# A change to a kernel

A Trainium2 kernel in Tile. Each change is traced through the code before it is run; then its result is given, and at the end why.

## The inputs

From the reference program:

~~~python
D_MODEL = 2048
BATCH = 1
SEQ = 256
DEPTH = 2
HEAD_DIM = 64
SGU_WIDTH = D_MODEL // 2
N_SGU_HEADS = SGU_WIDTH // HEAD_DIM
SGU_HEAD_DIM = SGU_WIDTH // N_SGU_HEADS
CHUNK = 128
ATTN_WIDTH = D_MODEL - SGU_WIDTH
N_Q_HEADS = ATTN_WIDTH // HEAD_DIM
N_KV_HEADS = 4
GROUP = N_Q_HEADS // N_KV_HEADS
WINDOW = 128
BLOCK = 128
NUM_BUCKETS = 32
MAX_DISTANCE = 128
IN_WIDTH = 2 * SGU_WIDTH + N_Q_HEADS * HEAD_DIM + 2 * N_KV_HEADS * HEAD_DIM
D_FF = -(-8 * D_MODEL // (3 * 256)) * 256
EPS = 1e-6
NEG_INF = -1e30
kernel_name = "hybrid_sgu_swa_sink_trunk"
_drawn_inputs = setup_inputs
def setup_inputs(seed: int = 0) -> dict:
    key = jax.random.key(seed)
    ks = jax.random.split(key, 20)
    f32 = jnp.float32
    nrm = lambda k, shape, sc: jax.random.normal(k, shape, f32) * sc
    gain = lambda k, shape: 1.0 + 0.02 * jax.random.normal(k, shape, f32)
    return {
        "x": jax.random.normal(ks[0], (BATCH, SEQ, D_MODEL), f32),
        "rel_bias": nrm(ks[1], (NUM_BUCKETS, N_Q_HEADS), 0.1),
        "norm1_g": gain(ks[2], (DEPTH, D_MODEL)),
        "w_in": nrm(ks[3], (DEPTH, D_MODEL, IN_WIDTH), D_MODEL ** -0.5),
        "sgu_norm_g": gain(ks[4], (DEPTH, N_SGU_HEADS, SGU_HEAD_DIM)),
        "sgu_w": nrm(ks[5], (DEPTH, N_SGU_HEADS, CHUNK, CHUNK), CHUNK ** -0.5),
        "sgu_b": gain(ks[6], (DEPTH, N_SGU_HEADS, CHUNK)),
        "q_norm_g": gain(ks[7], (DEPTH, HEAD_DIM)),
        "k_norm_g": gain(ks[8], (DEPTH, HEAD_DIM)),
        "sinks": nrm(ks[9], (DEPTH, N_Q_HEADS), 0.5),
        "out_norm_a": gain(ks[10], (DEPTH, SGU_WIDTH)),
        "out_norm_b": gain(ks[11], (DEPTH, ATTN_WIDTH)),
        "w_out": nrm(ks[12], (DEPTH, D_MODEL, D_MODEL), D_MODEL ** -0.5),
        "norm2_g": gain(ks[13], (DEPTH, D_MODEL)),
        "w_gate": nrm(ks[14], (DEPTH, D_MODEL, D_FF), D_MODEL ** -0.5),
        "w_up": nrm(ks[15], (DEPTH, D_MODEL, D_FF), D_MODEL ** -0.5),
        "w_down": nrm(ks[16], (DEPTH, D_FF, D_MODEL), D_FF ** -0.5),
    }
def setup_inputs(seed=0):
    import zlib
    import numpy as np
    out = dict(_drawn_inputs(seed))
    spreads = {}
    factors = {'sgu_norm_g': 7.437,
     'sgu_b': 4.959,
     'q_norm_g': 4.72,
     'k_norm_g': 4.646,
     'out_norm_a': 3.962,
     'out_norm_b': 3.755,
     'norm2_g': 3.852,
     'sinks': 5.55}
    for name, (base, spread) in spreads.items():
        noise = np.random.default_rng([zlib.crc32(name.encode()), seed]).standard_normal(out[name].shape)
        drawn = base * np.exp(spread * noise) if base else spread * noise
        out[name] = __import__('jax').numpy.asarray(drawn.astype(out[name].dtype))
    for name, factor in factors.items():
        out[name] = (out[name] * factor).astype(out[name].dtype)
    return out
~~~

## The kernel

This version passes the check below.

~~~python
import itertools
import math
from contextlib import ExitStack
import numpy as np
import concourse.bass as bass
import concourse.tile as tile
from concourse import mybir
from concourse.masks import make_identity
from concourse._compat import with_exitstack
F32 = mybir.dt.float32
F32R = mybir.dt.float32r
BF16 = mybir.dt.bfloat16
AF = mybir.ActivationFunctionType
ALU = mybir.AluOpType
AX = mybir.AxisListType
PSUM = bass.MemoryType.PSUM
P = 128
D = 2048
SEQ = 256
NTOK = SEQ // P
L = 2
HD = 64
NH = 16
NKV = 4
GRP = NH // NKV
WIN = 128
NBUCKET = 32
MAXDIST = 128
SW = 1024
DFF = 5632
NB = 512
KT = D // P
EPS = 1e-6
NEG = -1e30
NI = 3584 // NB
NFF = DFF // NB
ND = D // NB
S_BLOCKS = (1, 2, 3, 4, 5, 6, 7, 8, 9, 10)
GU_BLOCKS = tuple(b for b in range(NFF) if b not in S_BLOCKS)
CHUNK = (2, 3)
ACT_TILES = 8
HALVES = 30 * len(S_BLOCKS)
STD_UNITS = 8 * NFF + 16 * len(GU_BLOCKS)
TAIL = 16
WARM = 12
UNIT_AT = (7, 10, 13, 16, 20, 24)
KV_NORM = (13, 0)
Q_STEPS = 30
Q_FROM = 6
Q_UNITS = (18, 24)
Q1_AT = 6
SPATIAL_AT = ((5, 8), (6, 9))
U_AT = (((3, 6), (2, 3)), ((2, 6), (2, 3)))
END_AT = (((22, 26), (30, 32)), ((26, 28), (30, 32)))
C_G1 = 0
C_G2 = C_G1 + KT
C_GA = C_G2 + KT
C_GB = C_GA + KT // 2
C_SB = C_GB + KT // 2
C_SK = C_SB + NH
C_QG = C_SK + NH
C_KG = C_QG + 1
C_L = C_KG + 1
@with_exitstack
def trunk(ctx, tc, x, xt, w_in, w_q, w_out, w_gate, w_up, w_down, sgu_w, sgu_g, consts,
          band, out):
    nc = tc.nc
    cp = ctx.enter_context(tc.tile_pool(name="cp", bufs=1))
    wp = ctx.enter_context(tc.tile_pool(name="wp", bufs=1))
    tp = ctx.enter_context(tc.tile_pool(name="tp", bufs=8))
    zp = ctx.enter_context(tc.tile_pool(name="zp", bufs=8))
    ap = ctx.enter_context(tc.tile_pool(name="ap", bufs=2))
    sp = ctx.enter_context(tc.tile_pool(name="sp", bufs=4))
    pa = ctx.enter_context(tc.tile_pool(name="pa", bufs=5, space=PSUM))
    pd = ctx.enter_context(tc.tile_pool(name="pd", bufs=2, space=PSUM))
    pm = ctx.enter_context(tc.tile_pool(name="pm", bufs=1, space=PSUM))
    def f(t):
        return t.bitcast(F32)
    def raw_load(src, parts=1):
        raw = wp.tile([P, 2, NB], F32, tag="raw", name="raw", bufs=7)
        n = 2 // parts
        for i in range(parts):
            nc.sync.dma_start(raw[:, i * n : (i + 1) * n, :], src[:, i * n : (i + 1) * n, :])
        return raw
    def split2(raw):
        wh = wp.tile([P, 2, NB], F32R, tag="wh", name="wh", bufs=5)
        wl = wp.tile([P, 2, NB], F32R, tag="wl", name="wl", bufs=4)
        step = 2 if clock[0] > 1 else 1
        for j in range(0, 2, step):
            src = raw[:, j : j + step, :]
            nc.scalar.copy(wh[:, j : j + step, :], src)
            nc.vector.tensor_tensor(
                wl[:, j : j + step, :], src, f(wh[:, j : j + step, :]), ALU.subtract
            )
        return wh, wl
    clock = [0]
    serial = itertools.count()
    pending = []
    def later(delay, fn):
        pending.append((clock[0] + delay, next(serial), fn))
    def tick(w=1.0):
        clock[0] += w
        due = sorted((e for e in pending if e[0] <= clock[0]), key=lambda e: e[:2])
        pending[:] = [e for e in pending if e[0] > clock[0]]
        for e in due:
            e[2]()
    def new_acc(pool=pa, tag="acc"):
        return [pool.tile([P, NB], F32, tag=tag, name=f"{tag}{t}") for t in range(NTOK)]
    turns = itertools.count()
    solo = [False]
    def small_ps(shape, name):
        if solo[0]:
            return pm.tile(shape, F32, tag="sm", name=name)
        pool, tag = ((pm, "sm"), (pd, "dacc"), (pd, "dacc"), (pa, "acc"))[next(turns) % 4]
        return pool.tile(shape, F32, tag=tag, name=name)
    def mm3(acc, ah, al, wh, wl, first, last, again=False):
        nc.tensor.matmul(acc, ah, wh, start=first, stop=False, skip_group_check=again)
        nc.tensor.matmul(acc, ah, wl, start=False, stop=False, skip_group_check=again)
        nc.tensor.matmul(acc, al, wh, start=False, stop=last, skip_group_check=again)
    def unit(src, acts, acc, first, last, again=False):
        raw = raw_load(src, 2 if clock[0] < 4 else 1)
        wh, wl = split2(raw)
        for j in range(2):
            act, aj = acts[j]
            for t in range(NTOK):
                ts = slice(t * P, (t + 1) * P)
                mm3(
                    acc[t], act[:, 0, aj, ts], act[:, 1, aj, ts], wh[:, j, :], wl[:, j, :],
                    first and j == 0, last and j == 1, again,
                )
        tick()
    def product(srcs, pairs):
        acc = new_acc(pd, "dacc") if solo[0] else new_acc()
        n = len(srcs)
        for i, src in enumerate(srcs):
            unit(src, [(pairs[i], 0), (pairs[i], 1)], acc, i == 0, i == n - 1)
            yield
        return acc
    def run(steps, each=lambda: None):
        while True:
            try:
                next(steps)
            except StopIteration as e:
                return e.value
            each()
    cst = cp.tile([P, L, C_L], F32, tag="cst", name="cst")
    nc.sync.dma_start(cst, consts)
    junk = zp.tile([P, NB], BF16, tag="z", name="junk")
    nc.vector.memset(junk, 1.0)
    heat = small_ps([P, NB], "heat")
    for i in range(WARM):
        nc.tensor.matmul(heat, junk[:, :P], junk, start=i == 0, stop=i == WARM - 1)
    mhalf = cp.tile([P, 16], F32, tag="mhalf", name="mhalf")
    nc.vector.memset(mhalf, -0.5)
    tab = cp.tile([P, 16], F32, tag="tab", name="tab")
    nc.scalar.copy(tab, mhalf)
    ident = cp.tile([P, P], F32, tag="ident", name="ident")
    make_identity(nc, ident)
    def small(shape, name):
        return sp.tile(shape, F32, tag=name, name=name)
    anchor = [None]
    def inv_rms(ss, n, width):
        ms = small([P, n], f"ms{n}")
        nc.vector.tensor_scalar(ms, ss, 1.0 / width, EPS, ALU.mult, ALU.add)
        r = small([P, n], f"ir{n}")
        anchor[0] = nc.gpsimd.tensor_tensor(r, ms, mhalf[:, :n], ALU.pow)
        return r
    def split_gain(ps, lay, col, tag):
        pair = tp.tile([P, 2, 2, SEQ], F32R, tag=tag, name=tag)
        for j in range(2):
            g = cst[:, lay, col + j : col + j + 1]
            nc.scalar.activation(pair[:, 0, j, :], ps[:, j, :], AF.Copy, scale=g)
            nc.vector.scalar_tensor_tensor(
                pair[:, 1, j, :], ps[:, j, :], g, f(pair[:, 0, j, :]), ALU.mult, ALU.subtract
            )
        return pair
    def transpose_pair(blocks, ps=None):
        ps = small_ps([P, 2, SEQ], "ps_t") if ps is None else ps
        for j in range(2):
            for t in range(NTOK):
                nc.tensor.transpose(
                    ps[:, j, t * P : (t + 1) * P], blocks[t][:, j * P : (j + 1) * P], ident
                )
        return ps
    def sum_sq(dst, src):
        void = zp.tile([P, NB], BF16, tag="z", name="void")
        nc.scalar.activation(void[:, : src.free_size()], src, AF.Square, accum_out=dst)
    def finish_rms(ss, width):
        tot = small([P, NTOK], "tot")
        nc.vector.tensor_reduce(tot, ss, AX.X, ALU.add)
        r = inv_rms(tot, NTOK, width)
        return [r[:, t : t + 1] for t in range(NTOK)]
    def head_inv(zs, n, then):
        sqs = []
        for z in zs:
            sq = zp.tile([P, NB], F32, tag="z", name="sq")
            nc.scalar.activation(sq[:, : n * HD], z, AF.Square)
            sqs.append(sq)
        def power():
            ss = small([P, NTOK * n], f"hs{n}")
            for t, sq in enumerate(sqs):
                nc.vector.tensor_reduce(
                    ss[:, t * n : (t + 1) * n],
                    sq[:, : n * HD].rearrange("p (h d) -> p h d", d=HD), AX.X, ALU.add,
                )
            r = inv_rms(ss, NTOK * n, HD)
            later(1.5, lambda: then([r[:, t * n : (t + 1) * n] for t in range(NTOK)]))
        later(1, power)
    def bc(a, n):
        return a.unsqueeze(2).to_broadcast([P, a.shape[1], n])
    xres = cp.tile([P, NTOK, D], F32, tag="xres", name="xres")
    pairs1 = []
    ss1 = small([P, NTOK, ND], "ss4")
    def gained(ps, lay, col):
        g = zp.tile([P, 2, SEQ], F32, tag="z", name="g")
        for j in range(2):
            nc.scalar.activation(
                g[:, j, :], ps[:, j, :], AF.Copy, scale=cst[:, lay, col + j : col + j + 1]
            )
        return g
    def extend(g, pool, tag):
        q = g.rearrange("p j (t c) -> p (j t) c", t=NTOK)
        e = zp.tile([P, 4, P], F32, tag="z", name="e")
        nc.vector.tensor_tensor(
            e[:, 0:2, :], q[:, 0::3, :], q[:, 1:2, :].to_broadcast([P, 2, P]), ALU.subtract
        )
        nc.vector.scalar_tensor_tensor(
            e[:, 2, :], e[:, 0, :], -1.0, q[:, 3, :], ALU.mult, ALU.subtract
        )
        nc.vector.scalar_tensor_tensor(
            e[:, 3, :], e[:, 2, :], -1.0, q[:, 2, :], ALU.mult, ALU.subtract
        )
        x = pool.tile([P, 2, 4, P], F32R, tag=tag, name="ext", bufs=8)
        nc.scalar.copy(x[:, 0], e)
        nc.vector.tensor_tensor(x[:, 1], e, f(x[:, 0]), ALU.subtract)
        return x
    def combine(ps, lay, col, ext):
        g = gained(ps, lay, col)
        pair = tp.tile([P, 2, 2, SEQ], F32R, tag="hT", name="hT")
        nc.scalar.copy(pair[:, 0], g)
        nc.vector.tensor_tensor(pair[:, 1], g, f(pair[:, 0]), ALU.subtract)
        ext.append(extend(g, ap, "big"))
        return pair
    def seven(src, pairs, ext, out, end=lambda sg: None):
        bank = [pa.tile([P, NB], F32, tag="acc", name=f"m{i}") for i in range(5)]
        def s_unit(raw, m, i, op, first, last):
            wh, wl = split2(raw)
            for j in range(2):
                ah, al = (op(2 * i + j, h) for h in range(2))
                mm3(
                    bank[m], ah, al, wh[:, j, :], wl[:, j, :], first and j == 0,
                    last and j == 1, m in (0, 2),
                )
            tick(0.5)
        def a_op(k, t):
            return lambda p, h: pairs[p][:, h, k, t * P : (t + 1) * P]
        def e_op(n):
            return lambda p, h: ext[p][:, h, n, :]
        kept = []
        for i in range(4):
            b11 = raw_load(src(0, 0, i))
            b12 = raw_load(src(0, 1, i))
            b22 = raw_load(src(1, 1, i))
            t2 = ap.tile([P, 2, NB], F32, tag="spt", name="t2", bufs=4)
            first, last = i == 0, i == 3
            s_unit(b11, 0, i, a_op(0, 0), first, last)
            yield
            nc.vector.tensor_tensor(b11, b11, b12, ALU.add)
            nc.vector.tensor_tensor(t2, b11, b22, ALU.add)
            s_unit(b11, 1, i, e_op(1), first, last)
            yield
            nc.vector.tensor_tensor(b12, b12, b22, ALU.add)
            s_unit(t2, 3, i, e_op(2), first, last)
            nc.gpsimd.dma_start(t2, src(1, 0, i), accum_op=ALU.add)
            yield
            s_unit(b22, 4, i, e_op(3), first, last)
            yield
            s_unit(b12, 2, i, e_op(0), first, last)
            yield
            kept.append(t2)
        m0, c12, c21, c22 = (
            zp.tile([P, NB], F32, tag="z", name=v) for v in ("m0", "c12", "c21", "c22")
        )
        nc.scalar.copy(m0, bank[0])
        nc.vector.tensor_tensor(m0, bank[3], m0, ALU.add)
        yield
        def add(out, x, y):
            nc.vector.tensor_tensor(out, x, y, ALU.add)
        steps = {
            0: lambda: add(c21, bank[2], m0),
            1: lambda: (nc.scalar.copy(bank[2], c21), add(c12, bank[1], m0)),
            2: lambda: (add(c22, bank[1], c21), add(c12, bank[4], c12)),
            5: lambda: out(0, bank[0], m0, c12),
        }
        for i in range(8):
            if i < 4:
                s_unit(raw_load(src(1, 0, i)), 0, i, a_op(1, 0), False, i == 3)
            else:
                s_unit(kept[i - 4], 2, i - 4, a_op(1, 1), False, i == 7)
            yield
            steps.get(i, lambda: None)()
        later(1, lambda: out(1, bank[2], c21, c22))
        end([m0, c21])
        yield
    def q_product(lay, pairs, ext):
        q = {"k": 0}
        q["steps"] = seven(
            lambda r, c, i: w_q[lay, c, i, r], pairs, ext, lambda *a: q["out"](*a)
        )
        return q
    def q_to(q, share):
        while q["k"] < min(share, 1) * Q_STEPS:
            solo[0] = True
            next(q["steps"])
            q["k"] += 1
            solo[0] = q["k"] < Q_STEPS
    ext1 = []
    def first_pair(p, pairs=pairs1, ext=ext1):
        xr = zp.tile([P, 2, SEQ], F32, tag="z", name="xr")
        nc.sync.dma_start(xr, xt[:, 2 * p : 2 * p + 2, :])
        pairs.append(split_gain(xr, 0, C_G1 + 2 * p, "hT"))
        later(1.5, lambda: ext.append(extend(gained(xr, 0, C_G1 + 2 * p), tp, "aT")))
    def load_x(t, h, ss=ss1):
        c = slice(h * D // 2, (h + 1) * D // 2)
        nc.sync.dma_start(xres[:, t, c], x[t * P : (t + 1) * P, c])
        for n in range(2 * h, 2 * h + 2):
            sum_sq(ss[:, t, n : n + 1], xres[:, t, n * NB : (n + 1) * NB])
    for p in range(2):
        first_pair(p)
    for p in range(2, KT // 2):
        later(p - 1, lambda p=p: first_pair(p))
    for i in range(2 * NTOK):
        later(8 + 3 * i, lambda i=i: load_x(i // 2, i % 2))
    now_q = q_product(0, pairs1, ext1)
    for lay in range(L):
        layer = {}
        def begin(lay=lay, layer=layer, ss1=ss1):
            layer["rstd1"] = finish_rms(ss1, D)
            nsink = small([P, NH], "nsink")
            nc.vector.tensor_scalar(nsink, cst[:, lay, C_SK : C_SK + NH], -1.0, None, ALU.mult)
            layer["nsink"] = nsink
            nr = small([P, NTOK], "nr")
            layer["nrstd1"] = [nr[:, t : t + 1] for t in range(NTOK)]
            for t in range(NTOK):
                nc.vector.tensor_scalar(
                    layer["nrstd1"][t], layer["rstd1"][t], -1.0, None, ALU.mult
                )
        zkv = []
        kT = zp.tile([P, 2, SEQ], F32, tag="z", name="kT")
        def kv_norm(acc, lay=lay, layer=layer, zkv=zkv, kT=kT):
            kd = []
            zz = ap.tile([P, NTOK, NB], F32, tag="big", name="zkv", bufs=8)
            for t in range(NTOK):
                zkv.append(zz[:, t])
                if lay > 0:
                    nc.scalar.activation(zz[:, t], acc[t], AF.Copy, scale=layer["rstd1"][t])
                else:
                    nc.scalar.copy(zz[:, t], acc[t])
            def scaled(inv):
                for t in range(NTOK):
                    k = zp.tile([P, NKV, HD], F32, tag="z", name="k")
                    kin = zkv[t][:, : NKV * HD].rearrange("p (h d) -> p h d", d=HD)
                    nc.vector.tensor_tensor(k, kin, bc(inv[t], HD), ALU.mult)
                    kd.append(k.rearrange("p h d -> p (h d)"))
            def to_T():
                ps = transpose_pair(kd)
                nc.scalar.activation(kT, ps, AF.Copy, scale=cst[:, lay, C_KG : C_KG + 1])
            def norm():
                if lay == 0:
                    for t in range(NTOK):
                        nc.scalar.mul(zkv[t], zkv[t], layer["rstd1"][t])
                head_inv([z[:, : NKV * HD] for z in zkv], NKV, scaled)
                later(5, to_T)
            later(KV_NORM[lay], norm)
        qT = [
            ap.tile([P, 4, SEQ], F32, tag="big", name=f"qT{b}", bufs=8) for b in range(2)
        ]
        qz = ([], [])
        def q_out(t, psum, z, c, layer=layer, qz=qz):
            nc.scalar.activation(z, psum, AF.Copy, scale=layer["rstd1"][t])
            qz[0].append(z)
            qz[1].append(c)
        def q_norm(b, lay=lay, layer=layer, qT=qT, qz=qz):
            qn = qz[b]
            if b == 1:
                for t in range(NTOK):
                    nc.scalar.mul(qn[t], qn[t], layer["nrstd1"][t])
            def scaled(inv):
                for t in range(NTOK):
                    z3 = qn[t].rearrange("p (h d) -> p h d", d=HD)
                    nc.vector.tensor_tensor(z3, z3, bc(inv[t], HD), ALU.mult)
            head_inv(qn, 8, scaled)
            def to_T(c):
                ps = transpose_pair([qn[t][:, 2 * c * P : (2 * c + 2) * P] for t in range(NTOK)])
                nc.scalar.activation(
                    qT[b][:, 2 * c : 2 * c + 2, :], ps, AF.Copy,
                    scale=cst[:, lay, C_QG : C_QG + 1],
                )
            for c in range(2):
                later(3 + 2 * c, lambda c=c: to_T(c))
        ssb = small([P, NTOK, 2], "ssb")
        ob = {}
        bias = {}
        pairs_b = [None] * NKV
        def load_bias(g, bias=bias):
            bt = ap.tile([P, GRP, SEQ], F32, tag="big", name="bias", bufs=8)
            nc.gpsimd.dma_start(bt, band[g])
            bias[g] = bt
        def attend(gp, t, i0, n, zkv=zkv, kT=kT, qT=qT, ob=ob, bias=bias, layer=layer):
            nk = (t + 1) * P
            nh = 2 * n
            isl = slice(i0, i0 + n)
            nsink = layer["nsink"].rearrange("p (g i) -> p g i", i=GRP)[:, 2 * gp : 2 * gp + 2, isl]
            s = ap.tile([P, 2, n, nk], F32, tag="spt", name="s", bufs=4)
            ps = [small_ps([P, n, nk], f"ps_s{r}") for r in range(2)]
            for i in range(n):
                for r in range(2):
                    rows = slice(HD * r, HD * r + HD)
                    nc.tensor.matmul(
                        ps[r][:, i, :], qT[gp][rows, i0 + i, t * P : (t + 1) * P], kT[rows, gp, :nk],
                        start=True, stop=True,
                    )
            for r in range(2):
                nc.vector.scalar_tensor_tensor(
                    s[:, r], ps[r], 1.0 / math.sqrt(HD), bias[2 * gp + r][:, isl, SEQ - nk :],
                    ALU.mult, ALU.add,
                )
            def row(name):
                return small([P, 2 * GRP], name)[:, :nh].rearrange("p (r i) -> p r i", r=2)
            m, nm, es, den, rden = (row(v) for v in ("m", "nm", "es", "den", "rden"))
            nc.vector.tensor_reduce(m, s, AX.X, ALU.max)
            nc.vector.scalar_tensor_tensor(nm, m, -1.0, nsink, ALU.mult, ALU.min)
            nc.vector.tensor_tensor(es, nm, nsink, ALU.subtract)
            def exps():
                for r in range(2):
                    for i in range(n):
                        nc.scalar.activation(
                            s[:, r, i], s[:, r, i], AF.Exp, bias=nm[:, r, i : i + 1],
                            accum_out=den[:, r, i : i + 1],
                        )
                nc.scalar.activation(es, es, AF.Exp)
            s8 = s.rearrange("p r i (b k) -> p (r i b) k", k=P)
            pts = []
            def turn():
                pt = ap.tile([P, 8, P], F32, tag="spt", name="pt", bufs=4)
                pts.append(pt)
                for half in range(2):
                    pst = small_ps([P, 4, P], "ps_p")
                    for i in range(4):
                        nc.tensor.transpose(pst[:, i, :], s8[:, 4 * half + i, :], ident)
                    nc.scalar.copy(pt[:, 4 * half : 4 * half + 4], pst)
            def weigh():
                pt = pts[0]
                nc.vector.tensor_tensor(rden, den, es, ALU.add)
                nc.vector.reciprocal(rden, rden)
                pv = small_ps([P, 2, n, HD], "ps_v")
                for r in range(2):
                    cols = slice((NKV + 2 * gp + r) * HD, (NKV + 2 * gp + r + 1) * HD)
                    for i in range(n):
                        for b in range(t + 1):
                            nc.tensor.matmul(
                                pv[:, r, i], pt[:, (r * n + i) * (t + 1) + b, :], zkv[b][:, cols],
                                start=b == 0, stop=b == t,
                            )
                if (gp, t) not in ob:
                    ob[gp, t] = zp.tile([P, NB], F32, tag="z", name="ob")
                o4 = ob[gp, t].rearrange("p (r i d) -> p r i d", r=2, d=HD)[:, :, isl]
                nc.vector.tensor_tensor(
                    o4, pv, rden.unsqueeze(3).to_broadcast([P, 2, n, HD]), ALU.mult
                )
            later(1, exps)
            later(2.95, turn)
            later(5, weigh)
        def attend_end(gp, r, lay=lay, ob=ob, ssb=ssb, pairs_b=pairs_b):
            if r == 0:
                for t in range(NTOK):
                    sum_sq(ssb[:, t, gp : gp + 1], ob[gp, t])
            g = 2 * gp + r
            ps = transpose_pair([ob[gp, t][:, r * 2 * P : (r + 1) * 2 * P] for t in range(NTOK)])
            pairs_b[g] = split_gain(ps, lay, C_GB + 2 * g, "aT")
        gate = {}
        def v_gate(b, acc, lay=lay, layer=layer, gate=gate):
            wm = ap.tile([P, 8, P], F32, tag="big", name="wm", bufs=8)
            with tc.issue_after(layer["anchor"].ins):
                nc.gpsimd.dma_start(wm, sgu_w[lay, :, 8 * b : 8 * b + 8, :])
            nc.gpsimd.affine_select(
                out=wm, in_=wm, pattern=[[0, 8], [1, P]], compare_op=ALU.is_ge, fill=0.0,
                base=0, channel_multiplier=-1,
            )
            gb = zp.tile([P, NB], F32, tag="z", name="gb")
            nc.gpsimd.dma_start(gb, sgu_g[lay, b * NB : (b + 1) * NB].partition_broadcast(P))
            v = ap.tile([P, NTOK, NB], F32, tag="big", name="v", bufs=8)
            vh = v.rearrange("p c (h d) -> p h c d", d=HD)
            gate[b] = v
            def spatial(half):
                hs = slice(4 * half, 4 * half + 4)
                ps = small_ps([P, 4, NTOK, HD], "ps_g")
                for h in range(4):
                    nc.tensor.matmul(
                        ps[:, h], wm[:, 4 * half + h, :], vh[:, 4 * half + h],
                        start=True, stop=True,
                    )
                sb = cst[:, lay, C_SB + 8 * b + 4 * half : C_SB + 8 * b + 4 * half + 4]
                for t in range(NTOK):
                    nc.vector.tensor_tensor(vh[:, hs, t], ps[:, :, t], bc(sb, HD), ALU.add)
            for t in range(NTOK):
                nc.scalar.activation(v[:, t], acc[t], AF.Gelu, scale=layer["rstd1"][t])
            def scaled(inv):
                for t in range(NTOK):
                    v3 = v[:, t].rearrange("p (h d) -> p h d", d=HD)
                    nc.vector.tensor_tensor(v3, v3, bc(inv[t], HD), ALU.mult)
                    nc.vector.tensor_tensor(v[:, t], v[:, t], gb, ALU.mult)
            head_inv([v[:, t] for t in range(NTOK)], 8, scaled)
            for half in range(2):
                later(SPATIAL_AT[lay][half], lambda half=half: spatial(half))
        ssa = small([P, NTOK, 2], "ssa")
        pairs_a = []
        def u_gated(b, acc, lay=lay, layer=layer, gate=gate, ssa=ssa, pairs_a=pairs_a):
            us = []
            for t in range(NTOK):
                u = zp.tile([P, NB], F32, tag="z", name="u")
                nc.scalar.activation(u, acc[t], AF.Gelu, scale=layer["rstd1"][t])
                us.append(u)
            def gated():
                for t, u in enumerate(us):
                    nc.vector.tensor_tensor(u, u, gate[b][:, t], ALU.mult)
            def squares():
                for t, u in enumerate(us):
                    sum_sq(ssa[:, t, b : b + 1], u)
            later(1, gated)
            later(2, squares)
            def to_T(c):
                ps = transpose_pair([us[t][:, 2 * c * P : (2 * c + 2) * P] for t in range(NTOK)])
                pairs_a.append(split_gain(ps, lay, C_GA + 4 * b + 2 * c, "aT"))
            for c in range(2):
                later(U_AT[lay][b][c], lambda c=c: to_T(c))
        def norm_block(n, ss, pairs, lay, col, ext=None):
            def to_T(c):
                lo = n * NB + 2 * c * P
                ps = pm.tile([P, 2, SEQ], F32, tag="sm", name="ps_n")
                transpose_pair([xres[:, t, lo : lo + 2 * P] for t in range(NTOK)], ps)
                at = col + 4 * n + 2 * c
                pairs.append(
                    split_gain(ps, lay, at, "hT") if ext is None else combine(ps, lay, at, ext)
                )
            for c in range(2):
                later(2 + c, lambda c=c: to_T(c))
            for t in range(NTOK):
                sum_sq(ss[:, t, n : n + 1], xres[:, t, n * NB : (n + 1) * NB])
        def block(nb, lay=lay, pairs=pairs1):
            return product([w_in[lay, nb, c] for c in range(KT // 2)], pairs)
        now_q["out"] = q_out
        count = [ND * 2 if lay > 0 else -Q_FROM]
        def with_q(q=now_q, count=count, lay=lay):
            count[0] += 1
            if count[0] > 0:
                q_to(q, count[0] / Q_UNITS[lay])
        later(1 if lay > 0 else 21, begin)
        kv_norm(run(block(4), with_q))
        acc = run(block(2), with_q)
        layer["anchor"] = anchor[0]
        v_gate(0, acc)
        if lay == 0:
            v_gate(1, run(block(3), with_q))
        later(1, lambda q_norm=q_norm: q_norm(0))
        later(Q1_AT, lambda q_norm=q_norm: q_norm(1))
        for g in range(2):
            load_bias(g)
        units = [(gp, t, i0, n) for gp in range(2) for t, i0, n in ((0, 0, GRP), (1, 0, 2), (1, 2, 2))]
        for i, (gp, t, i0, n) in enumerate(units):
            at = UNIT_AT[i]
            later(at, lambda gp=gp, t=t, i0=i0, n=n, attend=attend: attend(gp, t, i0, n))
            if i == 2:
                for g in range(2, NKV):
                    later(at, lambda g=g, load_bias=load_bias: load_bias(g))
        for gp in range(2):
            for r in range(2):
                later(END_AT[lay][gp][r], lambda gp=gp, r=r, attend_end=attend_end: attend_end(gp, r))
        rstds = {}
        def finish_mixed(kind, ss, rstds=rstds):
            rstds[kind] = finish_rms(ss, SW)
        later(END_AT[lay][1][0] + 1, lambda ssb=ssb, finish_mixed=finish_mixed: finish_mixed("b", ssb))
        if lay > 0:
            v_gate(1, run(block(3)))
        for b in range(2):
            u_gated(b, run(block(b)))
        later(3, lambda ssa=ssa, finish_mixed=finish_mixed: finish_mixed("a", ssa))
        ss2 = small([P, NTOK, ND], "ss4")
        pairs2 = []
        ext2 = []
        def part(kind, n, rstds=rstds):
            pairs, base = (pairs_b, NKV) if kind == "b" else (pairs_a, 0)
            acc = new_acc()
            for c in range(NKV):
                unit(w_out[lay, n, base + c], [(pairs[c], 0), (pairs[c], 1)], acc, c == 0, c == NKV - 1)
                yield
            for t in range(NTOK):
                xs = xres[:, t, n * NB : (n + 1) * NB]
                nc.vector.scalar_tensor_tensor(
                    xs, acc[t], rstds[kind][t], xs, ALU.mult, ALU.add
                )
        early = [part("a", n) for n in range(2)]
        for p in early:
            next(p)
            next(p)
        for p in early:
            run(p)
        for n in range(2, ND):
            run(part("a", n))
        for n in range(ND):
            run(part("b", n))
            norm_block(n, ss2, pairs2, lay, C_G2, ext2)
        rstd2 = finish_rms(ss2, D)
        nr = small([P, NTOK], "nr")
        nrstd2 = [nr[:, t : t + 1] for t in range(NTOK)]
        def negate(rstd2=rstd2, nrstd2=nrstd2):
            for t in range(NTOK):
                nc.vector.tensor_scalar(nrstd2[t], rstd2[t], -1.0, None, ALU.mult)
        later(2, negate)
        ss1 = small([P, NTOK, ND], "ss4")
        pairs1 = []
        ext1 = []
        final_out = lay == L - 1
        pairs_f = {}
        def act_T(b, c, sg, pairs_f=pairs_f):
            ps = pm.tile([P, 2, SEQ], F32, tag="sm", name="ps_f")
            transpose_pair([sg[t][:, 2 * c * P : (2 * c + 2) * P] for t in range(NTOK)], ps)
            pair = tp.tile([P, 2, 2, SEQ], F32R, tag="aT", name="aT")
            nc.scalar.copy(pair[:, 0], ps)
            nc.vector.tensor_tensor(pair[:, 1], ps, f(pair[:, 0]), ALU.subtract)
            pairs_f.setdefault(b, []).append(pair)
        held = []
        live = [0]
        def release(live=live, held=held, act_T=act_T):
            while held and live[0] < ACT_TILES:
                live[0] += 1
                act_T(*held.pop(0))
        def act_later(b, sg, held=held, release=release):
            for c in range(2):
                def ready(c=c):
                    held.append((b, c, sg))
                    release()
                later(2 + c, ready)
        def gated(t, psum, sg, c, rstd2=rstd2, nrstd2=nrstd2):
            nc.scalar.activation(sg, psum, AF.Silu, scale=rstd2[t])
            nc.vector.scalar_tensor_tensor(sg, c, nrstd2[t], sg, ALU.mult, ALU.mult)
        def s_block(b, lay=lay, pairs2=pairs2, ext2=ext2, gated=gated, act_later=act_later):
            return seven(
                lambda r, c, i: (w_gate, w_up)[c][lay, b, i, r], pairs2, ext2, gated,
                lambda sg: act_later(b, sg),
            )
        seven_done = [False]
        def s_stream(s_block=s_block):
            for b in S_BLOCKS:
                yield from s_block(b)
        seeds = []
        left = [NFF]
        def even(b, w, lay=lay, pairs2=pairs2):
            acc = new_acc(pd, "dacc")
            for i in range(4):
                for q in range(2):
                    acts = [(pairs2[2 * i + j], q) for j in range(2)]
                    unit(w[lay, b, i, q], acts, acc, i == 0 and q == 0, i == 3 and q == 1)
                    yield True
            return acc
        def gate_up(b, even=even, act_later=act_later, seeds=seeds, left=left):
            acc = yield from even(b, w_gate)
            sg = []
            for t in range(NTOK):
                s = zp.tile([P, NB], F32, tag="z", name="sg")
                nc.scalar.activation(s, acc[t], AF.Silu, scale=rstd2[t])
                sg.append(s)
            acc = yield from even(b, w_up)
            for t in range(NTOK):
                nc.vector.scalar_tensor_tensor(
                    sg[t], acc[t], rstd2[t], sg[t], ALU.mult, ALU.mult
                )
                later(1.5 + 0.5 * t, lambda t=t: left[0] < NFF or seeds[0](0, t))
            act_later(b, sg)
        accs = {}
        full = {}
        def seed(n, t, accs=accs, final_out=final_out, seven_done=seven_done):
            if (n, t) not in accs:
                on_pa = seven_done[0] and (final_out or n == 1)
                pool, tag = (pa, "acc") if on_pa else (pd, "dacc")
                accs[n, t] = pool.tile([P, NB], F32, tag=tag, name=f"{tag}{t}")
                nc.scalar.copy(accs[n, t], xres[:, t, n * NB : (n + 1) * NB])
        seeds.append(seed)
        def flush(t, full=full):
            if t in full:
                full.pop(t)()
        def turn_over(t, token, nxt, full=full, flush=flush, seed=seed):
            if full.get(t) is token:
                flush(t)
                if nxt is not None:
                    seed(nxt, t)
        def down(blocks, lay=lay, pairs_f=pairs_f, norm_block=norm_block, ss1=ss1, pairs1=pairs1, ext1=ext1, left=left, live=live, release=release, accs=accs, full=full, seed=seed, flush=flush, turn_over=turn_over):
            left[0] -= len(blocks)
            final = left[0] == 0
            last = final and lay == L - 1
            def out_of(n, t, acc):
                parts = 2 if last and n == ND - 1 else 1
                w = NB // parts
                for i in range(parts):
                    cs = slice(n * NB + i * w, n * NB + (i + 1) * w)
                    xs = xres[:, t, cs]
                    nc.scalar.copy(xs, acc[:, i * w : (i + 1) * w])
                    if last:
                        nc.sync.dma_start(out[t * P : (t + 1) * P, cs], xs)
                if t == NTOK - 1 and final and lay < L - 1:
                    norm_block(n, ss1, pairs1, lay + 1, C_G1, ext1)
            for n in range(ND):
                for t in range(NTOK):
                    if seven_done[0] and (last or n == 1):
                        seed(n, t)
                        flush(t)
                    else:
                        flush(t)
                        seed(n, t)
                if seven_done[0] and n < (ND - 1 if last else 2):
                    for t in range(NTOK):
                        seed(n + 1, t)
                acc = [accs.pop((n, t)) for t in range(NTOK)]
                for k, b in enumerate(blocks):
                    for c in range(2):
                        pair = pairs_f[b][c]
                        unit(
                            w_down[lay, b, n, c], [(pair, 0), (pair, 1)], acc,
                            False, k == len(blocks) - 1 and c == 1, True,
                        )
                        if n == ND - 1:
                            live[0] -= 1
                            release()
                        yield True
                end = final and n == ND - 1
                for t in range(NTOK):
                    token = lambda n=n, t=t, acc=acc: out_of(n, t, acc[t])
                    full[t] = token
                    if end:
                        flush(t)
                    else:
                        nxt = (n + 1) % ND
                        later(1 + 0.5 * t, lambda t=t, token=token, nxt=nxt: turn_over(t, token, nxt))
        def std_stream(gate_up=gate_up, down=down, pairs_f=pairs_f, left=left):
            gus = list(GU_BLOCKS)
            downed = set()
            while left[0]:
                full = [b for b in sorted(pairs_f) if len(pairs_f[b]) == 2 and b not in downed]
                rest = left[0] == len(full)
                if len(full) >= (CHUNK[0] if downed else 1) or rest:
                    blocks = full[: CHUNK[1]]
                    downed.update(blocks)
                    yield from down(blocks)
                elif gus:
                    yield from gate_up(gus.pop(0))
                else:
                    yield False
        other = std_stream()
        done = 0
        for k, _ in enumerate(s_stream()):
            while done * HALVES < (k + 1) * (STD_UNITS - TAIL) and next(other, False):
                done += 1
        seven_done[0] = True
        if lay < L - 1:
            now_q = q_product(lay + 1, pairs1, ext1)
        done = -2 * ND
        for went in other:
            if not went:
                tick()
                continue
            done += 1
            if lay < L - 1 and done > 0:
                q_to(now_q, done / Q_UNITS[1])
def _bucket(dist):
    n = np.maximum(dist, 0)
    exact = NBUCKET // 2
    nf = np.maximum(n, 1).astype(np.float32)
    large = exact + (
        np.log(nf / np.float32(exact)) / np.float32(math.log(MAXDIST / exact))
        * np.float32(NBUCKET - exact)
    ).astype(np.int32)
    return np.where(n < exact, n, np.minimum(large, NBUCKET - 1))
def _blocks(w):
    l, k, n = w.shape
    return np.ascontiguousarray(
        w.reshape(l, k // (2 * P), 2, P, n // NB, NB).transpose(0, 4, 1, 3, 2, 5)
    )
def _parities(w):
    l, k, n = w.shape
    return w.reshape(l, k // (4 * P), 2, 2, P, n // NB, NB).transpose(0, 5, 1, 3, 4, 2, 6)
def _cols(g):
    return g.reshape(-1, P).T
def kernel(**inputs):
    import concourse.bacc as bacc
    from concourse.bass_utils import run_bass_kernel_spmd
    a = {k: np.asarray(v) for k, v in inputs.items()}
    x = a["x"].reshape(SEQ, D)
    xt = x.T.reshape(KT, P, SEQ).transpose(1, 0, 2)
    consts = np.concatenate(
        [
            np.concatenate(
                [
                    _cols(a["norm1_g"][l]),
                    _cols(a["norm2_g"][l]),
                    _cols(a["out_norm_a"][l]),
                    _cols(a["out_norm_b"][l]),
                    a["sgu_b"][l].T,
                    np.broadcast_to(a["sinks"][l], (P, NH)),
                    np.concatenate([a["q_norm_g"][l]] * 2)[:, None],
                    np.concatenate([a["k_norm_g"][l]] * 2)[:, None],
                ],
                axis=1,
            )[:, None]
            for l in range(L)
        ],
        axis=1,
    )
    dist = np.arange(P)[:, None] + P - np.arange(SEQ)[None]
    valid = (dist >= 0) & (dist < WIN)
    band = np.where(valid[..., None], a["rel_bias"][_bucket(dist)], np.float32(NEG))
    band = band.transpose(2, 0, 1).reshape(NKV, GRP, P, SEQ).transpose(0, 2, 1, 3)
    q0, q1 = 2 * SW, 2 * SW + NH * HD
    wq = a["w_in"][:, :, q0:q1].reshape(L, D, 2, 2, GRP, HD).transpose(0, 1, 2, 4, 3, 5)
    w_in = np.concatenate([a["w_in"][:, :, :q0], a["w_in"][:, :, q1:]], axis=2)
    down = a["w_down"].reshape(L, NFF, 2, 2, P, ND, NB).transpose(0, 1, 5, 2, 4, 3, 6)
    arrays = {
        "x": x,
        "xt": xt,
        "w_in": _blocks(w_in),
        "w_q": _parities(wq.reshape(L, D, NH * HD)),
        "w_out": _blocks(a["w_out"]),
        "w_gate": _parities(a["w_gate"]),
        "w_up": _parities(a["w_up"]),
        "w_down": down,
        "sgu_w": a["sgu_w"].transpose(0, 3, 1, 2),
        "sgu_g": a["sgu_norm_g"].reshape(L, SW),
        "consts": consts,
        "band": band,
    }
    arrays = {f"in_{k}_dram": np.ascontiguousarray(v) for k, v in arrays.items()}
    nc = bacc.Bacc("TRN2", target_bir_lowering=False, num_devices=1, dynamic_dma_scratch_size=4096)
    args = [
        nc.dram_tensor(k, v.shape, mybir.dt.from_np(v.dtype), kind="ExternalInput").ap()
        for k, v in arrays.items()
    ]
    args.append(nc.dram_tensor("out_0_dram", (SEQ, D), F32, kind="ExternalOutput").ap())
    with tile.TileContext(nc) as tc:
        trunk(tc, *args)
    r = run_bass_kernel_spmd(nc, [arrays], core_ids=[0])
    return r.results[0]["out_0_dram"].reshape(1, SEQ, D)
~~~

## The check

Each version is built for the chip and then run in the instruction-level simulator with its race detector on. The run must end, and the outputs must be finite and agree with the reference within bounds. A version can fail by a data race, a semaphore race, a deadlock, NaN or inf, wrong values, a read of memory that it has not written, or a refusal by the build. The simulator fills memory that was never written with NaN and refuses most reads of bytes that still belong to an earlier tile. Tile gives a tile its slot at its first write; tiles of one tag take their slots in the order in which the code first writes them, while other ready work may be reordered; a deadlock over slots is found when the kernel is built.

## Change 1, to the kernel above

~~~diff
--- before.py
+++ after.py
@@ -43,15 +43,19 @@
 STD_UNITS = 8 * NFF + 16 * len(GU_BLOCKS)
 TAIL = 16
 WARM = 12
-UNIT_AT = (7, 10, 13, 16, 20, 24)
+UNIT_AT = (8, 11, 14, 17, 21, 25)
 KV_NORM = (13, 0)
 Q_STEPS = 30
-Q_FROM = 6
-Q_UNITS = (18, 24)
+Q_FROM = 8
+Q_UNITS = (16, 24)
 Q1_AT = 6
-SPATIAL_AT = ((5, 8), (6, 9))
-U_AT = (((3, 6), (2, 3)), ((2, 6), (2, 3)))
-END_AT = (((22, 26), (30, 32)), ((26, 28), (30, 32)))
+Q_T = (((4, 6), (6, 9)), ((4, 6), (4, 7)))
+SPATIAL_AT = (((5, 8), (6, 9)), ((6, 9), (7, 10)))
+U_AT = (((2, 5), (2, 3)), ((3, 7), (2, 3)))
+END_AT = (((23, 27), (31, 33)), ((22, 27), (31, 33)))
+FF_FIRST = 3
+EXT_AT = 5
+GATE_LOAD = ((14, 23), (5, 15))
 C_G1 = 0
 C_G2 = C_G1 + KT
 C_GA = C_G2 + KT
@@ -129,8 +133,8 @@
                     first and j == 0, last and j == 1, again,
                 )
         tick()
-    def product(srcs, pairs):
-        acc = new_acc(pd, "dacc") if solo[0] else new_acc()
+    def product(srcs, pairs, *pool):
+        acc = new_acc(*pool)
         n = len(srcs)
         for i, src in enumerate(srcs):
             unit(src, [(pairs[i], 0), (pairs[i], 1)], acc, i == 0, i == n - 1)
@@ -315,11 +319,17 @@
             q["k"] += 1
             solo[0] = q["k"] < Q_STEPS
     ext1 = []
+    xrs = [None]
     def first_pair(p, pairs=pairs1, ext=ext1):
-        xr = zp.tile([P, 2, SEQ], F32, tag="z", name="xr")
-        nc.sync.dma_start(xr, xt[:, 2 * p : 2 * p + 2, :])
+        if p % 2 == 0:
+            xrs[0] = ap.tile([P, 4, SEQ], F32, tag="big", name="xr", bufs=8)
+            if p > 0:
+                nc.sync.dma_start(xrs[0], xt[:, 2 * p : 2 * p + 4, :])
+        xr = xrs[0][:, 2 * (p % 2) : 2 * (p % 2) + 2, :]
+        if p < 2:
+            nc.sync.dma_start(xr, xt[:, 2 * p : 2 * p + 2, :])
         pairs.append(split_gain(xr, 0, C_G1 + 2 * p, "hT"))
-        later(1.5, lambda: ext.append(extend(gained(xr, 0, C_G1 + 2 * p), tp, "aT")))
+        later(EXT_AT + 0.5 * p, lambda: ext.append(extend(gained(xr, 0, C_G1 + 2 * p), tp, "aT")))
     def load_x(t, h, ss=ss1):
         c = slice(h * D // 2, (h + 1) * D // 2)
         nc.sync.dma_start(xres[:, t, c], x[t * P : (t + 1) * P, c])
@@ -397,7 +407,7 @@
                     scale=cst[:, lay, C_QG : C_QG + 1],
                 )
             for c in range(2):
-                later(3 + 2 * c, lambda c=c: to_T(c))
+                later(Q_T[lay][b][c], lambda c=c: to_T(c))
         ssb = small([P, NTOK, 2], "ssb")
         ob = {}
         bias = {}
@@ -479,16 +489,19 @@
             ps = transpose_pair([ob[gp, t][:, r * 2 * P : (r + 1) * 2 * P] for t in range(NTOK)])
             pairs_b[g] = split_gain(ps, lay, C_GB + 2 * g, "aT")
         gate = {}
-        def v_gate(b, acc, lay=lay, layer=layer, gate=gate):
+        def gate_load(b, lay=lay, layer=layer, gate=gate):
             wm = ap.tile([P, 8, P], F32, tag="big", name="wm", bufs=8)
-            with tc.issue_after(layer["anchor"].ins):
+            with tc.issue_after(anchor[0].ins):
                 nc.gpsimd.dma_start(wm, sgu_w[lay, :, 8 * b : 8 * b + 8, :])
             nc.gpsimd.affine_select(
                 out=wm, in_=wm, pattern=[[0, 8], [1, P]], compare_op=ALU.is_ge, fill=0.0,
                 base=0, channel_multiplier=-1,
             )
+            gate[b] = wm
+        def v_gate(b, acc, lay=lay, layer=layer, gate=gate):
+            wm = gate[b]
             gb = zp.tile([P, NB], F32, tag="z", name="gb")
-            nc.gpsimd.dma_start(gb, sgu_g[lay, b * NB : (b + 1) * NB].partition_broadcast(P))
+            nc.scalar.dma_start(gb, sgu_g[lay, b * NB : (b + 1) * NB].partition_broadcast(P))
             v = ap.tile([P, NTOK, NB], F32, tag="big", name="v", bufs=8)
             vh = v.rearrange("p c (h d) -> p h c d", d=HD)
             gate[b] = v
@@ -512,7 +525,7 @@
                     nc.vector.tensor_tensor(v[:, t], v[:, t], gb, ALU.mult)
             head_inv([v[:, t] for t in range(NTOK)], 8, scaled)
             for half in range(2):
-                later(SPATIAL_AT[lay][half], lambda half=half: spatial(half))
+                later(SPATIAL_AT[lay][b][half], lambda half=half: spatial(half))
         ssa = small([P, NTOK, 2], "ssa")
         pairs_a = []
         def u_gated(b, acc, lay=lay, layer=layer, gate=gate, ssa=ssa, pairs_a=pairs_a):
@@ -547,8 +560,8 @@
                 later(2 + c, lambda c=c: to_T(c))
             for t in range(NTOK):
                 sum_sq(ss[:, t, n : n + 1], xres[:, t, n * NB : (n + 1) * NB])
-        def block(nb, lay=lay, pairs=pairs1):
-            return product([w_in[lay, nb, c] for c in range(KT // 2)], pairs)
+        def block(nb, *pool, lay=lay, pairs=pairs1):
+            return product([w_in[lay, nb, c] for c in range(KT // 2)], pairs, *pool)
         now_q["out"] = q_out
         count = [ND * 2 if lay > 0 else -Q_FROM]
         def with_q(q=now_q, count=count, lay=lay):
@@ -556,12 +569,13 @@
             if count[0] > 0:
                 q_to(q, count[0] / Q_UNITS[lay])
         later(1 if lay > 0 else 21, begin)
-        kv_norm(run(block(4), with_q))
-        acc = run(block(2), with_q)
-        layer["anchor"] = anchor[0]
-        v_gate(0, acc)
+        beside = (pd, "dacc")
+        kv_norm(run(block(4, *(beside if lay > 0 else ())), with_q))
+        later(GATE_LOAD[lay][0], lambda gate_load=gate_load: gate_load(0))
+        later(GATE_LOAD[lay][1], lambda gate_load=gate_load: gate_load(1))
+        v_gate(0, run(block(2, *beside), with_q))
         if lay == 0:
-            v_gate(1, run(block(3), with_q))
+            v_gate(1, run(block(3, *beside), with_q))
         later(1, lambda q_norm=q_norm: q_norm(0))
         later(Q1_AT, lambda q_norm=q_norm: q_norm(1))
         for g in range(2):
@@ -757,8 +771,10 @@
                     yield False
         other = std_stream()
         done = 0
+        while done < FF_FIRST and next(other):
+            done += 1
         for k, _ in enumerate(s_stream()):
-            while done * HALVES < (k + 1) * (STD_UNITS - TAIL) and next(other, False):
+            while done < FF_FIRST + (k + 1) * (STD_UNITS - TAIL - FF_FIRST) / HALVES and next(other, False):
                 done += 1
         seven_done[0] = True
         if lay < L - 1:
~~~

### Trace

1. Hunks in order.
   - Constants: later `UNIT_AT`, `Q_FROM` 8, `Q_UNITS` (16, 24), new `Q_T`, `SPATIAL_AT` per block, `U_AT`, `END_AT`, `FF_FIRST`, `EXT_AT`, `GATE_LOAD`.
   - `product`/`block`: the PSUM pool becomes an argument instead of following `solo`.
   - `first_pair`: `xr` moves from tag z to tag big, one tile per two pairs; `extend` is delayed.
   - `q_norm`: transposes timed by `Q_T`.
   - `gate_load`: the `wm` DMA and `affine_select` leave `v_gate` and use `anchor[0]`; the `gb` DMA moves to `nc.scalar`.
   - Call site: kv on pa (layer 0) or pd (layer 1), block 2 and layer 0's block 3 on pd.
   - Feed-forward: three standard units precede the seven-product stream.

2. `xr` bytes. p=0 allocates `xrs[0]` and loads rows 0:2; p=1 loads rows 2:4 of the same tile. p=2 allocates and loads `xt[:, 4:8]`; p=3 uses its second half at clock 2, before p=4 replaces `xrs[0]` at clock 3. p=6 loads 12:16, and KT is 16. Each closure holds its own `xr` slice. Every half is written before it is read.

3. Does `ext` lag the q product? Appends fall due at 5, 5.5, 7, 8.5, 10, 11.5, 13 and 14.5, in pair order. `count` starts at -8, so block 4 (8 units) ends with count 0 at clock 8 and q has not started. Block 2's first unit takes the clock to 9; then 1/16 of 30 gives two q steps. Step 1 reads ext 0 and 1. Step 6 needs ext 2 and 3, step 11 needs 4 and 5, and step 16 needs 6 and 7. Count 6 ends with k=12 near clock 20, after the last append. No index error.

4. PSUM. Block 4 in layer 0 takes two of five pa slots, and `kv_norm` copies them out before `seven` writes its five banks. Block 2 takes both pd slots while `solo` is still False for one unit. Could a `small_ps` ask for pd there? The entries due by clock 9 are pairs, extends and `load_x`; none uses `small_ps`. From then `solo` is True and helpers use pm. k reaches 30 only after block 3's last unit (count 16), and `v_gate(1)` then drains pd. In layer 1 `solo` is already True from the tail of the previous layer, and the `beside` argument puts kv and block 2 on pd beside the five pa banks; block 3 uses pa after q ends.

5. Is `gate[b]` set before `v_gate`, and is `anchor[0]` non-None? Layer 0: `gate_load(0)` is due at 8+14=22. After unit 7 the clock is 21, which fires `begin`, whose `inv_rms` sets the anchor; the lower serial puts it before `norm`. The next two q half-ticks reach 22 and `wm` is loaded. Block 2 ends at 8+8+7.5=23.5. `gate_load(1)` is due at 31; block 3 ends at 8+16+14=38. Layer 1: block 2 takes 8 units and 8 half-ticks, ending at kv+12, and 5 precedes it; the second load at 15 precedes block 3's end at kv+20. `wm` is taken before `gate[b] = v`, so `spatial` keeps the right tile. The `issue_after` edge points to an earlier Pool instruction, so no cycle arises.

6. `gb` on ACT. It is a plain fp32 load from DRAM with a repeated source. The Trainium skill's DMA page puts plain transfers on SP or ACT and allows a source to repeat. The operand is legal, and `scaled` reads it afterwards through Tile's dependency.

7. Layer 0 order from S=38. q out(1) at S+1 has a lower serial than `q_norm(0)`. `qT[0]` is written at 5 and 7; the first attend is at 8. `qT[1]` is written at 12 and 15; gp 1 starts at 17. Weighs: gp 0 by 14+5=19, before 23; gp 1 by 25+5=30, before 31. `spatial` is due at clocks 28.5 and 31.5, then S+6 and S+9; `gated` runs at S+9 and S+17. `pairs_a` arrive at 10, 13, 18, 19; part "a" reads 0 and 1 from 16, and 2 and 3 from 20. `pairs_b` arrive at 23, 27, 31, 33; part "b" starts at 32 and reads index 3 at 35. `rstds["b"]` is set at 32.

8. Layer 1 from B, the end of block 2. `qT[0]` at 5 and 7; `qT[1]` at 10 and 13, before 17. gp 0 ends at 19, before 22. `spatial` runs at 6 and 9, then 15 and 18; `gated` at 17 and 25. `pairs_a` arrive at 19, 23, 26, 27; part "a" starts at 24 and reaches index 2 at 28. All are in order.

9. Slots of big (8). Layer 0: four `xr` plus `zkv` is 5, and the `xr` tiles are done by 15. At S+5: zkv, v0, wm1, v1, two biases, qT0 is 7. By S+14 wm1 and v0 have had their last reads, leaving room for qT1 and two biases. Layer 1: the 8 `ext1` tiles have their last e_op at step 19, and count 16 gives k=20 before `zkv` is written. At B+8: zkv, wm0, v0, b0, b1, wm1, qT0, v1 is exactly 8. qT1 at B+10 follows wm0's last read at B+9. At B+14 eight are live, but the third attend reads b0 and b1 before the two new bias loads in code order. No allocation waits for a read emitted later.

10. Slots of z (8). At S: kT, four q tiles, gb and two squares is 8; at S+1 the gate's `power` reads its squares before `q_norm(0)` allocates. In layer 1 near B+26: kT, four `ob`, two `u` is 7, plus one transient void. The second void follows the first one's only access. This closes too.

11. `FF_FIRST`. At the end of part "b", `pairs2` holds indices 0 to 5; three units need up to 3, and the last two pairs arrive within those three ticks. pd is idle then, and `ps_n` uses pm. The pacing bound at k=299 is 3+300*85/300=88, the same 16 units left as before, so q in the next layer again starts with share 8/24 and meets `count` 8. Where a chunk is not ready, `yield False` only delays it to a later step.

12. Forecast. No fault was found that is met on any schedule. The riskiest new access is the early `wm` tile in layer 1, which fills big to 8 at B+8; it closes because `spatial` at B+9 emits wm0's last read before qT1 is written, and the third attend reads b0 and b1 before `load_bias` for groups 2 and 3. The version is expected to pass.

Verdict before the run: it passes the check (chance of passing: 86 in 100).

### Result

The version passed the check.

## Why change 1 passed

A near version deadlocked:

~~~text
DeadlockException: Deadlock detected!
Tile m4_390 (needed by I-479, InstMatmult from kernel.py::121) is waiting for a slot of tag 'acc' of pool 'pa' (bufs=5); all of that tag's slots are held by acc0_356, acc1_357, m0_386, m1_387, m3_389.
Tile wh_665 (needed by I-667, InstTensorCopy from kernel.py::95) is waiting for a slot of tag 'wh' (without tag= or offset=, a tile's tag is its name) of pool 'wp' (bufs=5); all of that tag's slots are held by wh_475, wh_513, wh_620, wh_630, wh_642.
[cut]
~~~

From that version to this one:

~~~diff
--- before.py
+++ after.py
@@ -134,6 +134,6 @@
                 )
         tick()
-    def product(srcs, pairs):
-        acc = new_acc(pd, "dacc") if solo[0] else new_acc()
+    def product(srcs, pairs, *pool):
+        acc = new_acc(*pool)
         n = len(srcs)
         for i, src in enumerate(srcs):
@@ -498,9 +498,9 @@
                 base=0, channel_multiplier=-1,
             )
+            gate[b] = wm
+        def v_gate(b, acc, lay=lay, layer=layer, gate=gate):
+            wm = gate[b]
             gb = zp.tile([P, NB], F32, tag="z", name="gb")
-            nc.gpsimd.dma_start(gb, sgu_g[lay, b * NB : (b + 1) * NB].partition_broadcast(P))
-            gate[b] = wm, gb
-        def v_gate(b, acc, lay=lay, layer=layer, gate=gate):
-            wm, gb = gate[b]
+            nc.scalar.dma_start(gb, sgu_g[lay, b * NB : (b + 1) * NB].partition_broadcast(P))
             v = ap.tile([P, NTOK, NB], F32, tag="big", name="v", bufs=8)
             vh = v.rearrange("p c (h d) -> p h c d", d=HD)
@@ -561,6 +561,6 @@
             for t in range(NTOK):
                 sum_sq(ss[:, t, n : n + 1], xres[:, t, n * NB : (n + 1) * NB])
-        def block(nb, lay=lay, pairs=pairs1):
-            return product([w_in[lay, nb, c] for c in range(KT // 2)], pairs)
+        def block(nb, *pool, lay=lay, pairs=pairs1):
+            return product([w_in[lay, nb, c] for c in range(KT // 2)], pairs, *pool)
         now_q["out"] = q_out
         count = [ND * 2 if lay > 0 else -Q_FROM]
@@ -570,10 +570,11 @@
                 q_to(q, count[0] / Q_UNITS[lay])
         later(1 if lay > 0 else 21, begin)
-        kv_norm(run(block(4), with_q))
+        beside = (pd, "dacc")
+        kv_norm(run(block(4, *(beside if lay > 0 else ())), with_q))
         later(GATE_LOAD[lay][0], lambda gate_load=gate_load: gate_load(0))
         later(GATE_LOAD[lay][1], lambda gate_load=gate_load: gate_load(1))
-        v_gate(0, run(block(2), with_q))
+        v_gate(0, run(block(2, *beside), with_q))
         if lay == 0:
-            v_gate(1, run(block(3), with_q))
+            v_gate(1, run(block(3, *beside), with_q))
         later(1, lambda q_norm=q_norm: q_norm(0))
         later(Q1_AT, lambda q_norm=q_norm: q_norm(1))
~~~

The easiest place to break is the `acc` ring of `pa`, with five slots. `seven` needs all five as `bank`, so a product beside it that still has units to emit must not hold two of them when the fourth bank is written.

With `Q_FROM = 8`, q starts only after block 2's first unit. `new_acc` runs before that, while `solo[0]` is still False, so the near version's `new_acc(pd, "dacc") if solo[0] else new_acc()` put block 2 on `pa`. After its second unit, count 2 of 16 gives four q steps, writing m0, m1, m3 and m4. Two accumulators plus three banks fill the ring, matching the message: m4_390 waits while acc0_356, acc1_357 (block 2's, since `kv_norm` had already copied block 4's out), m0, m1 and m3 hold. Block 2 still has six units to emit before `v_gate` reads it, and first writes of one tag keep code order. The full `wh` ring is likely the other side of the cycle.

The new line `v_gate(0, run(block(2, *beside), with_q))` puts block 2 in `pd`; layer 0's block 3 and layer 1's block 4 follow. Layer 0's block 4 may use `pa`, because q starts after it. The earlier kernel was protected by `Q_FROM = 6`: q began inside block 4, so `solo[0]` was True when block 2 allocated.

The rule comes from the code's pool sizes, Tile's first-write rule and the message.

The trace in hindsight. The forecast was right. Step 4 decided it: block 2 takes both `pd` slots while `solo` is still False for one unit, so `seven` keeps its five `pa` banks.

Step 10 is false in "kT, four `ob`, two `u` is 7". The attend at B+25 reads kT last, and the fourth `ob` is first written by the weigh at B+26, so the count there is six; the error is on the safe side.

The pass settles the doubts about the `big` and `z` rings, the `wm` timing and the `gb` load on ACT for the build and simulator only; a chip run is not run.

To carry over. When a change delays the start of a product that fills a PSUM tag, check which pool each product beside it takes at the moment its accumulators are allocated, especially where a flag set only by the other product's start chooses the pool.
